# A change to a kernel

A Trainium2 kernel in Tile for eight cores. Each change is traced through the code before it is run; then its result is given, and at the end why.

## The inputs

From the reference program:

~~~python
D_MODEL = 1024
BATCH = 1
SEQ = 256
DEPTH = 4
GRID_W = 64
CTX_LEN = 256
N_MIXERS = 3
N_A = (DEPTH + 2) // 3
N_B = (DEPTH + 1) // 3
N_C = DEPTH // 3
SSM_EXPAND = 2
SSM_D_INNER = SSM_EXPAND * D_MODEL
SSM_HEAD_DIM = 64
SSM_HEADS = SSM_D_INNER // SSM_HEAD_DIM
SSM_STATE = 128
SSM_GROUPS = 8
SSM_CONV = 5
SSM_CHUNK = 128
SSM_BC_DIM = SSM_GROUPS * SSM_STATE
SSM_CONV_DIM = SSM_D_INNER + 2 * SSM_BC_DIM
SSM_IN_DIM = SSM_D_INNER + SSM_CONV_DIM + 2 * SSM_HEADS
ATTN_HEADS = 16
ATTN_KV_HEADS = 4
ATTN_HEAD_DIM = 64
ATTN_WIDTH = ATTN_HEADS * ATTN_HEAD_DIM
ATTN_KV_WIDTH = ATTN_KV_HEADS * ATTN_HEAD_DIM
ATTN_IN_DIM = ATTN_WIDTH + 2 * ATTN_KV_WIDTH + ATTN_WIDTH
ATTN_Q_BLOCK = 128
ROPE_THETA = 10000.0
POOL_WIDTH = 2 * D_MODEL
POOL_WINDOWS = (2, 4, 8, 16)
POOL_GROUPS = len(POOL_WINDOWS)
POOL_GROUP_DIM = POOL_WIDTH // POOL_GROUPS
DEEPNORM_ALPHA = (2 * DEPTH) ** 0.25
DEEPNORM_BETA = (8 * DEPTH) ** -0.25
LN_EPS = 1e-5
RMS_EPS = 1e-6
F32 = jnp.float32
~~~

The reference program's inputs, by name, type and shape, before any split over the cores:

~~~text
x: bfloat16 [1, 256, 1024]
c: bfloat16 [1, 1024]
ctx: bfloat16 [1, 256, 1024]
c_ctx: bfloat16 [1024]
mod_w: bfloat16 [4, 1024, 3072]
mod_b: bfloat16 [4, 3072]
ln_g: bfloat16 [4, 1024]
ln_b: bfloat16 [4, 1024]
ssm_w_in: bfloat16 [2, 1024, 6208]
ssm_conv_w: bfloat16 [2, 5, 4096]
ssm_conv_b: bfloat16 [2, 4096]
ssm_dt_bias: bfloat16 [2, 2, 32]
ssm_a_log: bfloat16 [2, 2, 32]
ssm_d: bfloat16 [2, 32]
ssm_norm_g: bfloat16 [2, 2048]
ssm_w_out: bfloat16 [2, 2048, 1024]
attn_w_in: bfloat16 [1, 1024, 2560]
attn_q_norm: bfloat16 [1, 64]
attn_k_norm: bfloat16 [1, 64]
attn_w_out: bfloat16 [1, 1024, 1024]
pool_w_in: bfloat16 [1, 1024, 4096]
pool_group_w: bfloat16 [1, 4, 512, 512]
pool_scale: bfloat16 [1, 2048]
pool_w_out: bfloat16 [1, 2048, 1024]
~~~

## The kernel

This version passes the check below. Parts that the changes do not touch are left out, as marked.

~~~python
import math
import ml_dtypes
import numpy as np
import concourse.bass as bass
from concourse import mybir
BF = mybir.dt.bfloat16
F32 = mybir.dt.float32
I32 = mybir.dt.int32
HF = mybir.dt.float16
FR = mybir.dt.float32r
ALU = mybir.AluOpType
ACTF = mybir.ActivationFunctionType
AX = mybir.AxisListType
G8 = [list(range(8))]
ALL = ("core_a", "core_b", "hbm")
ALPHA = 8.0 ** 0.25
LN_EPS = 1e-5
RMS_EPS = 1e-6
XS = 2.0 ** -7
CS = 2.0 ** -5
YS = XS * CS
NEG = -1e30
# ... lines 23 to 35 left out
def _constants():
# ... lines 37 to 54 left out
    cols = np.tile(np.arange(64), 4).astype(np.float32)
    ang = np.concatenate([rows[:, None] * inv, cols[:, None] * inv], axis=-1)
    cos, sin = np.cos(ang), np.sin(ang)
    cs = np.concatenate([cos, cos, -sin, sin], axis=1).astype(np.float32)
    cs = cs.reshape(2, 128, 128).transpose(1, 0, 2).copy()
    bf = ml_dtypes.bfloat16
    return sq.astype(bf), pool.astype(bf), cs
def kernel(tc, ins, outs):
    nc = tc.nc
    V, S, P, T = nc.vector, nc.scalar, nc.gpsimd, nc.tensor
# ... lines 65 to 72 left out
    with (
        tc.sbuf_pool(name="const", bufs=1) as cp,
        tc.sbuf_pool(name="work", bufs=2) as wp,
        tc.psum_pool(name="ps", bufs=8) as pp,
        tc.tile_pool(name="dr", bufs=1, space=bass.MemoryType.DRAM) as dp,
    ):
        def ps(shape, dt=F32):
            return pp.tile(shape, dt, name="ps", tag="ps")
        alias = {"sqq": "th", "qn": "y2", "r1": "xp", "r2": "xc", "pu": "xc", "pl": "xp", "pr0": "E", "pr1": "E", "pr2": "M",
                 "pr3": "M", "pt0": "yg", "pt1": "tm", "gs": "zs", "qt": "EC", "qT": "xdt", "fr": "th", "fo": "hs", "yga": "cc", "u1": "dA"}
        nbufs = {"E": 2, "EC": 2, "M": 2, "Cs": 2, "xdt": 4, "xtl": 2, "hst": 4, "G": 2, "sm_": 2}
        def wk(shape, dt, name, s):
            tag = alias.get(name, name)
            return wp.tile(shape, dt, name=f"{name}_{s}", tag=f"{tag}{s}", bufs=nbufs.get(tag, 1))
        def load(out_, in_):
            return nc.sync.dma_start(out=out_, in_=in_)
        v1 = cp.tile([80, 128], BF, name="v1")
        load(v1[0:8, :], ins["c_ctx"].rearrange("(k p) -> k p", p=128))
        load(v1[8:16, :], ins["c"].rearrange("b (k p) -> (b k) p", p=128))
        load(v1[16:48, :], ins["ln_g"].rearrange("l (k p) -> (l k) p", p=128))
        load(v1[48:80, :], ins["ln_b"].rearrange("l (k p) -> (l k) p", p=128))
        sq = cp.tile([128, 6, 128], BF, name="sq")
        load(sq[:], sq_d[:, :, :])
        ident, mU, mL, nSL, nSU, ones = (sq[:, k, :] for k in range(6))
        mw0 = cp.tile([128, 8, 384], BF, name="mw0", tag="mw0")
        def mw_src(l):
            return ins["mod_w"][l].rearrange("(k p) n -> p k n", p=128)
        load(mw0[:], mw_src(0))
        xf = [cp.tile([128, 2, 1024], BF, name=f"xf{s}", tag=("bigB", "bigC")[s]) for s in range(2)]
        xin = [ins["ctx"][0], ins["x"][0]]
        load(xf[0][:], xin[0].rearrange("(c p) d -> p c d", p=128))
        v2 = cp.tile([96, 128], BF, name="v2")
        load(v2[:], ins["mod_b"].rearrange("l (k p) -> (l k) p", p=128))
        wm = [cp.tile([128, 8, 768], BF, name="wm0", tag="wm0"), None]
        wda = [cp.tile([128, 8, 64], BF, name=f"wda{l}") for l in range(2)]
        def load_ssm(l):
            w = ins["ssm_w_in"][l].rearrange("(k p) n -> p k n", p=128)
            load(wm[l][:, :, 256:512], w[:, :, bass.ds(pid * 256 + 2048, 256)])
            load(wda[l][:], w[:, :, 6144:6208])
            load(wm[l][:, :, 512:640], w[:, :, bass.ds(pid * 128 + 4096, 128)])
            load(wm[l][:, :, 640:768], w[:, :, bass.ds(pid * 128 + 5120, 128)])
            load(wm[l][:, :, 0:256], w[:, :, bass.ds(pid * 256, 256)])
        v3 = cp.tile([46, 128], BF, name="v3")
        brow = cp.tile([1, 2, 4, 128], BF, name="brow")
        cw, cb = ins["ssm_conv_w"].rearrange("l k c -> (l k) c"), ins["ssm_conv_b"]
        load(v3[0:20, :], cw[:, bass.ds(pid * 256, 256)].rearrange("k (i p) -> k i p", p=128))
        load(v3[20:30, :], cw[:, bass.ds(pid * 128 + 2048, 128)])
        load(v3[30:40, :], cw[:, bass.ds(pid * 128 + 3072, 128)])
        load(v3[40:44, :], ins["ssm_norm_g"].rearrange("l (k p) -> (l k) p", p=128))
        load(v3[44:46, :], ins["pool_scale"].rearrange("l (k p) -> (l k) p", p=128))
        load_ssm(0)
        load(xf[1][:], xin[1].rearrange("(c p) d -> p c d", p=128))
        xrow = cp.tile([64, 1024], BF, name="xrow")
# ... lines 126 to 131 left out
        dtb_b = cp.tile([128, 16], BF, name="dtb_b")
        load(dtb_b[:], ins["ssm_dt_bias"][:, :, :].flatten().partition_broadcast(128))
        alog_b = cp.tile([128, 16], BF, name="alog_b")
        load(alog_b[:], ins["ssm_a_log"][:, :, :].flatten().partition_broadcast(128))
        dsk_b = cp.tile([128, 2, 2], BF, name="dsk_b")
        for h in range(2):
            load(dsk_b[64 * h:64 * h + 64, :, :], ins["ssm_d"][:, h::2].partition_broadcast(64))
        mw12 = cp.tile([128, 2, 8, 384], BF, name="mw12", tag="bigA")
        load(mw12[:, 0], mw_src(1))
        load(mw12[:, 1], mw_src(2))
        mw3 = cp.tile([128, 8, 384], BF, name="mw3", tag="bigD")
        load(mw3[:], mw_src(3))
        wso = [cp.tile([128, 2, 1024], BF, name="wso0", tag="wso0"), None]
        def load_sso(l):
            load(wso[l][:], ins["ssm_w_out"][l].rearrange("(k p) n -> p k n", p=128))
        load_sso(0)
        gq_b = cp.tile([128, 2, 64], BF, name="gq_b")
        load(gq_b[:, 0, :], ins["attn_q_norm"][0].partition_broadcast(128))
        load(gq_b[:, 1, :], ins["attn_k_norm"][0].partition_broadcast(128))
        cs = cp.tile([128, 2, 128], F32, name="cs")
        load(cs[:], cs_d[:, :, :])
        wqkv = cp.tile([128, 8, 256], BF, name="wqkv")
        wg = cp.tile([128, 8, 128], BF, name="wg")
        aw = ins["attn_w_in"][0].rearrange("(k p) n -> p k n", p=128)
        load(wqkv[:, :, 0:128], aw[:, :, bass.ds(pid * 128, 128)])
        load(wqkv[:, :, 128:192], aw[:, :, bass.ds(grp * 64 + 1024, 64)])
        load(wqkv[:, :, 192:256], aw[:, :, bass.ds(grp * 64 + 1280, 64)])
        load(wg[:], aw[:, :, bass.ds(pid * 128 + 1536, 128)])
        wao = cp.tile([128, 1, 1024], BF, name="wao")
        load(wao[:, 0, :], ins["attn_w_out"][0])
        wpz = cp.tile([128, 8, 256], BF, name="wpz", tag="bigD")
        pw = ins["pool_w_in"][0].rearrange("(k p) n -> p k n", p=128)
        load(wpz[:], pw[:, :, bass.ds(pid * 256 + 2048, 256)])
        pmat = cp.tile([128, 2, 256], BF, name="pmat")
        load(pmat[:], pool_d[bass.ds(grp, 1), :, :, :].rearrange("a p c t -> p (a c) t"))
        gw = cp.tile([128, 4, 256], BF, name="gw")
        load(gw[:], ins["pool_group_w"][0, 0].rearrange("(k p) n -> p k n", p=128))
        wpo = cp.tile([128, 2, 1024], BF, name="wpo")
        load(wpo[:], ins["pool_w_out"][0].rearrange("(k p) n -> p k n", p=128))
        def rsqrt(v, n, nm, s):
            y = wk([128, n], F32, "rsq_y" + nm, s)
            a = wk([128, n], F32, "rsq_a" + nm, s)
            V.tensor_scalar(out=y[:].bitcast(I32), in0=v.bitcast(I32), scalar1=-0.5, scalar2=float(0x5F3759DF), op0=ALU.mult, op1=ALU.add)
            for _ in range(2):
                V.tensor_tensor(out=a[:], in0=y[:], in1=y[:], op=ALU.mult)
                V.scalar_tensor_tensor(out=a[:], in0=a[:], scalar=-0.5, in1=v, op0=ALU.mult, op1=ALU.mult)
                V.scalar_tensor_tensor(out=y[:], in0=a[:], scalar=1.5, in1=y[:], op0=ALU.add, op1=ALU.mult)
            return y
        def bc_in(ap, n):
            return ap.unsqueeze(len(ap.shape)).to_broadcast(list(ap.shape) + [n])
        def bc_mid(ap, n):
            return ap.unsqueeze(1).to_broadcast([ap.shape[0], n] + list(ap.shape[1:]))
        def columns(rows, n, nm, dt=F32):
            t_ps = ps([128, n], BF)
            T.transpose(t_ps[:], rows[0:n, :], ident[0:n, 0:n])
            t = cp.tile([128, n], dt, name=nm)
            V.tensor_copy(t[:], t_ps[:])
            return t
        v1t = columns(v1, 80, "v1t")
        th0 = cp.tile([128, 16], F32, name="th0")
        S.activation(th0[:], v1t[:, 0:16], ACTF.Tanh, scale=0.5)
        sc2 = cp.tile([128, 16], F32, name="sc2")
        V.scalar_tensor_tensor(out=sc2[:], in0=th0[:], scalar=1.0, in1=v1t[:, 0:16], op0=ALU.add, op1=ALU.mult)
        sc = cp.tile([128, 2, 8], HF, name="sc")
        V.tensor_scalar(out=sc[:].rearrange("p s k -> p (s k)"), in0=sc2[:], scalar1=0.5, scalar2=None, op0=ALU.mult)
        lng = v1t[:, 16:48].rearrange("p (l k) -> p l k", l=4)
        lnb = v1t[:, 48:80].rearrange("p (l k) -> p l k", l=4)
        msrc = [cp.tile([128, 1, 6], F32, name="msrc0"), cp.tile([128, 3, 6], F32, name="msrc1")]
        mdst = [cp.tile([128, 8, 1, 6], F32, name="mdst0"), cp.tile([128, 8, 3, 6], F32, name="mdst1")]
        mod = [None] * 4
        def mod_mm(w, dst):
            m_ps = ps([128, 3, 2])
            for ct in range(3):
                for k in range(8):
                    T.matmul(m_ps[:, ct, :], lhsT=w[:, k, ct * 128:(ct + 1) * 128], rhs=sc[:, :, k], start=(k == 0), stop=(k == 7))
            V.tensor_copy(dst, m_ps[:].rearrange("p a b -> p (a b)"))
        def mod_ag(j):
            src, dst = msrc[j], mdst[j]
            with tc.collective(replica_groups=G8, shared_outs=[dst[:]], sems=1) as cc:
                (recv,) = cc.sems
                inc = cc.remote_dma_broadcast_einops(
                    dst[:].rearrange("p r l f -> p r (l f)"), src[:].rearrange("p l f -> p (l f)"), remote_sem=recv, repeat="R p f -> S p R f")
                cc.wait_inc(recv, inc, acquire=[dst[:]])
# ... lines 215 to 217 left out
        def mod_fin(l):
            j, q = (0, 0) if l == 0 else (1, l - 1)
            m = cp.tile([128, 24, 2], F32, name=f"mod{l}")
            V.tensor_tensor(
                out=m[:].rearrange("p (r t) s -> p r t s", r=8),
                in0=mdst[j][:, :, q, :].rearrange("p r (t s) -> p r t s", t=3),
                in1=bc_in(v2t[:, 24 * l:24 * l + 24].rearrange("p (r t) -> p r t", r=8), 2), op=ALU.add)
            mod[l] = m
        AB = [None] * 5
        GATE = [None] * 4
        def make_ab(l):
            m = mod[l]
            A = cp.tile([128, 8, 2], F32, name=f"A{l}")
            V.tensor_scalar(out=A[:], in0=m[:, 8:16, :], scalar1=1.0, scalar2=None, op0=ALU.add)
            g = cp.tile([128, 8, 2], F32, name=f"gate{l}")
            V.tensor_scalar(out=g[:], in0=m[:, 16:24, :], scalar1=0.5 if l == 1 else 1.0, scalar2=None, op0=ALU.mult)
            if l == 0:
                B = m[:, 0:8, :]
            else:
                Bt = cp.tile([128, 8, 2], F32, name=f"B{l}")
                V.tensor_tensor(out=Bt[:], in0=bc_in(lnb[:, l - 1, :], 2), in1=A[:], op=ALU.mult)
                V.tensor_tensor(out=Bt[:], in0=Bt[:], in1=m[:, 0:8, :], op=ALU.add)
                V.tensor_tensor(out=A[:], in0=A[:], in1=bc_in(lng[:, l - 1, :], 2), op=ALU.mult)
                B = Bt[:]
            AB[l] = (A[:], B)
            GATE[l] = g
        xT = [[None, None], [None, None]]
        def x_transposes(s):
            for q in range(2):
                t = ps([128, 4, 256], BF)
                for k in range(4):
                    for c in range(2):
                        T.transpose(t[:, k, 128 * c:128 * c + 128], xf[s][:, c, (4 * q + k) * 128:(4 * q + k + 1) * 128], ident)
                xT[s][q] = t
        x_transposes(0)
        v3t = columns(v3, 46, "v3t")
        cwt = cp.tile([128, 40], F32, name="cwt")
        V.tensor_scalar(out=cwt[:], in0=v3t[:, 0:40], scalar1=0.5, scalar2=None, op0=ALU.mult)
        diag = []
        for l in range(2):
            d = cp.tile([128, 4, 5, 128], BF, name=f"diag{l}", tag=("diag0", "mw0")[l])
            diag.append(d)
        def make_diag(l):
            for i in range(4):
                for k in range(5):
                    row = 2 * (5 * l + k) + i if i < 2 else 20 + 10 * (i - 2) + 5 * l + k
                    V.tensor_scalar(out=diag[l][:, i, k, :], in0=ident, scalar1=cwt[:, row:row + 1], scalar2=None, op0=ALU.mult)
        make_diag(0)
        m16 = cp.tile([128, 2, 128], HF, name="m16")
        V.tensor_copy(m16[:], sq[:, 1:3, :])
        id16t = cp.tile([128, 128], HF, name="id16")
        V.tensor_copy(id16t[:], ident)
        id16 = id16t[:]
        sqr = cp.tile([128, 3, 128], FR, name="sqr")
        V.tensor_copy(sqr[:, 0, :], ident)
        V.tensor_copy(sqr[:, 1, :], ones)
        V.tensor_scalar(out=sqr[:, 2, :], in0=ones, scalar1=1.0 / 1024.0, scalar2=None, op0=ALU.mult)
        identr, onesr, meanr = (sqr[:, i, :] for i in range(3))
        halfrow = cp.tile([1, 256], BF, name="halfrow")
        V.memset(halfrow[:], 0.5)
        na = cp.tile([128, 2, 8], F32, name="na")
        S.activation(na[:].rearrange("p l d -> p (l d)"), alog_b[:], ACTF.Exp)
        dtb = cp.tile([128, 2, 8], F32, name="dtb")
        V.tensor_copy(dtb[:].rearrange("p l d -> p (l d)"), dtb_b[:])
        dsk = cp.tile([128, 4], F32, name="dsk")
        V.tensor_scalar(out=dsk[:], in0=dsk_b[:].rearrange("p l i -> p (l i)"), scalar1=YS, scalar2=None, op0=ALU.mult)
        ddiag = cp.tile([128, 4, 128], BF, name="ddiag")
        for j in range(4):
            V.tensor_scalar(out=ddiag[:, j, :], in0=ident, scalar1=dsk[:, j:j + 1], scalar2=None, op0=ALU.mult)
        wdt = [None, None]
        def make_wdt(l):
            w = cp.tile([128, 8, 2, 4], BF, name=f"wdt{l}")
            V.tensor_copy(w[:], wda[l][:].rearrange("p k (d h) -> p k d h", d=2)[:, :, :, bass.ds(pidv * 4, 4)])
            wdt[l] = w
        make_wdt(0)
        mod_fin(0)
        make_ab(0)
        H = [None, None]
        def send_h0(s):
            A, B = AB[0]
            h = wk([128, 8, 256], HF, "H", s)
            for q in range(2):
                for k in range(4):
                    kk = 4 * q + k
                    if q == 0:
                        S.activation(h[:, kk, :], xT[s][q][:, k, :], ACTF.Identity, scale=A[:, kk, s:s + 1], bias=B[:, kk, s:s + 1])
                    else:
                        V.tensor_scalar(out=h[:, kk, :], in0=xT[s][q][:, k, :], scalar1=A[:, kk, s:s + 1], scalar2=B[:, kk, s:s + 1], op0=ALU.mult, op1=ALU.add)
            H[s] = h[:].rearrange("p k t -> p t k")
        send_h0(0)
        x_transposes(1)
        send_h0(1)
        x_ps = ps([128, 8, 64], BF)
        for k in range(8):
            T.transpose(x_ps[:, k, :], xrow[:, k * 128:(k + 1) * 128], ident[0:64, 0:64])
        xa = [None, None]
        for s in range(2):
            xa[s] = wk([128, 8, 32], F32, "xa", s)
            S.mul(xa[s][:], x_ps[:, :, 32 * s:32 * s + 32], ALPHA)
        ghs = cp.tile([128, 4], F32, name="ghs")
        V.tensor_scalar(out=ghs[:], in0=v3t[:, 40:44], scalar1=0.5 / YS, scalar2=None, op0=ALU.mult)
        gh = cp.tile([128, 2], F32, name="gh")
        V.tensor_scalar(out=gh[:], in0=v3t[:, 44:46], scalar1=0.5, scalar2=None, op0=ALU.mult)
        alg = cp.tile([128, 4, 8], F32, name="alg")
        alb = cp.tile([128, 4, 8], F32, name="alb")
        V.tensor_scalar(out=alg[:], in0=lng, scalar1=ALPHA, scalar2=None, op0=ALU.mult)
        V.tensor_scalar(out=alb[:], in0=lnb, scalar1=ALPHA, scalar2=None, op0=ALU.mult)
        wso0r = cp.tile([128, 2, 1024], FR, name="wso0r")
        def fin_sso(l):
            for j in range(2):
                S.mul((wso0r if l == 0 else wso[l])[:, j, :], wso[l][:, j, :], ghs[:, 2 * l + j:2 * l + j + 1])
        def late_mods():
            mod_mm(mw12[:, 0], msrc[1][:, 0, :])
            mod_mm(mw12[:, 1], msrc[1][:, 1, :])
            mod_mm(mw3, msrc[1][:, 2, :])
            mod_ag(1)
            wm[1] = cp.tile([128, 8, 768], BF, name="wm1", tag="bigA")
            load_ssm(1)
        def late_consts():
            for l in range(1, 4):
                mod_fin(l)
                make_ab(l)
            make_diag(1)
            make_wdt(1)
            for j in range(2):
                S.mul(wpo[:, j, :], wpo[:, j, :], gh[:, j:j + 1])
            gq = cp.tile([128, 3, 64], F32, name="gq")
            V.tensor_copy(gq[:, 0:2, :], bc_mid(gq_b[:, 0, :], 2))
            V.tensor_copy(gq[:, 2, :], gq_b[:, 1, :])
            rc1 = cp.tile([128, 2, 3, 64], F32, name="rc1")
            rs1 = cp.tile([128, 2, 3, 64], F32, name="rs1")
            for c in range(2):
                P.tensor_tensor(out=rc1[:, c], in0=gq[:], in1=bc_mid(cs[:, c, 0:64], 3), op=ALU.mult)
                P.tensor_tensor(out=rs1[:, c, :, 0:32], in0=gq[:, :, 32:64], in1=bc_mid(cs[:, c, 64:96], 3), op=ALU.mult)
                P.tensor_tensor(out=rs1[:, c, :, 32:64], in0=gq[:, :, 0:32], in1=bc_mid(cs[:, c, 96:128], 3), op=ALU.mult)
            return gq, rc1, rs1
        def rhs(h, k):
            return h[:, :, k]
        def lhs(h, k, c):
            return h[:, 128 * c:128 * c + 128, k]
        def proj_pair(h, w, c0, n=2):
            t = ps([128, n, 256])
            for i in range(n):
                for k in range(8):
                    T.matmul(t[:, i, :], lhsT=w[:, k, c0 + 128 * i:c0 + 128 * i + 128], rhs=rhs(h, k), start=(k == 0), stop=(k == 7))
            return t
        def silu2(src, n, nm, s):
            th = wk([128, 2, 256], F32, "th", s)[:, 0:n]
            S.activation(th, src[:], ACTF.Tanh, scale=0.5)
            o = wk([128, n, 256], HF, nm, s)
            V.scalar_tensor_tensor(out=o[:], in0=th, scalar=1.0, in1=src[:], op0=ALU.add, op1=ALU.mult)
            return o
        def out_send(l, s, y, kt, w, ss):
            F = 288 if ss is not None else 256
            XD = FR if l == 0 else BF
            src = wk([128, 8, F], XD, "src", s)
            sv = src[:].rearrange("p s (a t) -> p a s t", t=32)
            if ss is not None:
                S.copy(sv[:, 8], ss[:].rearrange("p (s t) -> p s t", t=32))
            for pr in range(4):
                o_ps = ps([128, 2, 256])
                for i in range(2):
                    dt_ = 2 * pr + i
                    for k in range(kt):
                        T.matmul(o_ps[:, i, :], lhsT=w[:, k, dt_ * 128:(dt_ + 1) * 128], rhs=y[:, k, :], start=(k == 0), stop=(k == kt - 1))
                    e_in = o_ps[:, i, :].rearrange("p (s t) -> p s t", t=32)
                    g = GATE[l][:, dt_, s:s + 1]
                    if pr % 2 == 0 or i == 0:
                        S.mul(sv[:, dt_], e_in, g)
                    else:
                        V.tensor_scalar(out=sv[:, dt_], in0=e_in, scalar1=g, scalar2=None, op0=ALU.mult)
                if pr % 2 == 1 and pr < 3:
                    yield 0.4 * kt, 0.0
            rc = cp.tile([128, 8, F], XD, name=f"rc{s}", tag=("bigB", "bigC")[s])
            with tc.collective(replica_groups=G8, shared_outs=[rc[:]], sems=1) as cc:
                (recv,) = cc.sems
                inc = cc.remote_dma_broadcast_einops(rc[:], src[:], remote_sem=recv, rearrange="R p S f -> S p R f")
                cc.wait_inc(recv, inc, acquire=[rc[:]])
            yield 0.4 * kt, (6.0 if l == 0 else 4.0)
            idm = identr if l == 0 else ident
            ry = None
            if ss is not None:
                s2 = ps([128, 32])
                for r in range(8):
                    T.matmul(s2[:], lhsT=idm, rhs=rc[:, r, 256:288], start=(r == 0), stop=(r == 7))
            sm = ps([128, 256])
            for r in range(8):
                T.matmul(sm[:], lhsT=idm, rhs=rc[:, r, 0:256], start=(r == 0), stop=(r == 7))
            smv = sm[:].rearrange("p (k t) -> p k t", t=32)
            us = wk([128, 2, 8, 32], FR, "us", s)
            u = us[:, 0]
            if ss is not None:
                vv = wk([128, 32], F32, "vv", s)
                V.tensor_scalar(out=vv[:], in0=s2[:], scalar1=1.0 / (8192.0 * YS * YS), scalar2=RMS_EPS, op0=ALU.mult, op1=ALU.add)
                ry = rsqrt(vv[:], 32, "n", s)
                u1 = wk([128, 8, 32], F32, "u1", s)
                V.tensor_tensor(out=u1[:], in0=smv, in1=bc_mid(ry[:], 8), op=ALU.mult)
                V.tensor_tensor(out=u, in0=u1[:], in1=xa[s][:], op=ALU.add)
            else:
                V.tensor_tensor(out=u, in0=smv, in1=xa[s][:], op=ALU.add)
            S.square(us[:, 1], u)
            yield 2.2, (2.0 if ss is not None else 1.4)
            st = ps([128, 2, 32])
            for k in range(8):
                T.matmul(st[:, 0, :], lhsT=meanr, rhs=us[:, 0, k, :], start=(k == 0), stop=(k == 7))
            for k in range(8):
                T.matmul(st[:, 1, :], lhsT=meanr, rhs=us[:, 1, k, :], start=(k == 0), stop=(k == 7))
            msq = wk([128, 32], F32, "msq", s)
            S.square(msq[:], st[:, 0, :])
            var = wk([128, 32], F32, "var", s)
            V.scalar_tensor_tensor(out=var[:], in0=st[:, 1, :], scalar=LN_EPS, in1=msq[:], op0=ALU.add, op1=ALU.subtract)
            d = wk([128, 8, 32], F32, "d", s)
            V.tensor_tensor(out=d[:], in0=u, in1=bc_mid(st[:, 0, :], 8), op=ALU.subtract)
            A, B = AB[l + 1] if l < 3 else (None, None)
            dA = wk([128, 8, 32], F32, "dA", s)
            Acol = A[:, :, s] if l < 3 else lng[:, 3, :]
            Bcol = B[:, :, s] if l < 3 else lnb[:, 3, :]
            V.tensor_tensor(out=dA[:], in0=d[:], in1=bc_in(Acol, 32), op=ALU.mult)
            rl = rsqrt(var[:], 32, "n", s)
            V.tensor_tensor(out=dA[:], in0=dA[:], in1=bc_mid(rl[:], 8), op=ALU.mult)
            if l == 3:
                fo = wk([128, 8, 32], BF, "fo", s)
                V.tensor_tensor(out=fo[:], in0=dA[:], in1=bc_in(Bcol, 32), op=ALU.add)
                final(fo)
                return
            hs = wk([128, 32, 8], HF, "hs", s)
            V.tensor_tensor(out=hs[:].rearrange("p t k -> p k t"), in0=dA[:], in1=bc_in(Bcol, 32), op=ALU.add)
            h = wk([128, 256, 8], HF, "H", s)
            with tc.collective(replica_groups=G8, shared_outs=[h[:]], sems=1) as cc:
# ... lines 447 to 450 left out
            H[s] = h[:]
            if l < 2 or s == 1:
                xn = wk([128, 8, 32], F32, "xa", s)
                P.tensor_tensor(out=d[:], in0=d[:], in1=bc_mid(rl[:], 8), op=ALU.mult)
                P.tensor_tensor(out=d[:], in0=d[:], in1=bc_in(alg[:, l, :], 32), op=ALU.mult)
                P.tensor_tensor(out=xn[:], in0=d[:], in1=bc_in(alb[:, l, :], 32), op=ALU.add)
                xa[s] = xn
            yield 1.0, 8.0
        Hst = {}
        def mamba(l, j, s, full=True):
            h = H[s]
            W = wm[j]
            nt = 4 if full else 3
            xp = wk([128, 4, 260], HF, "xp", s)
            P.memset(xp[:, :, 0:2], 0.0)
# ... lines 466 to 468 left out
            yield 2.6, 0.0
            d_ps = ps([128, 2, 8])
            for c in range(2):
                for k in range(8):
                    T.matmul(d_ps[:, c, :], lhsT=lhs(h, k, c), rhs=wdt[j][:, k].rearrange("p d h -> p (d h)"), start=(k == 0), stop=(k == 7))
            xd = wk([128, 2, 8], F32, "xd", s)
            V.tensor_tensor(out=xd[:], in0=d_ps[:], in1=bc_mid(dtb[:, j, :], 2), op=ALU.add)
            ab = wk([128, 2, 8], F32, "ab", s)
            V.scalar_tensor_tensor(out=ab[:], in0=xd[:], scalar=-1.0, in1=xd[:], op0=ALU.mult, op1=ALU.max)
            e = wk([128, 2, 8], F32, "e", s)
            S.activation(e[:], ab[:], ACTF.Exp, scale=-1.0)
            q = wk([128, 2, 8], F32, "q", s)
            V.tensor_scalar(out=q[:], in0=e[:], scalar1=2.0, scalar2=None, op0=ALU.add)
            V.reciprocal(q[:], q[:])
            w0 = wk([128, 2, 8], F32, "w0", s)
            V.scalar_tensor_tensor(out=w0[:], in0=e[:], scalar=2.0, in1=q[:], op0=ALU.mult, op1=ALU.mult)
            E0 = wk([128, 2, 8], F32, "E0", s)
            S.activation(E0[:], w0[:], ACTF.Exp)
            na_ = wk([128, 2, 8], F32, "na_", s)
            V.scalar_tensor_tensor(out=na_[:], in0=e[:], scalar=1.0, in1=E0[:], op0=ALU.add, op1=ALU.subtract)
            nb_ = wk([128, 2, 8], F32, "nb_", s)
            V.scalar_tensor_tensor(out=nb_[:], in0=e[:], scalar=1.0, in1=E0[:], op0=ALU.add, op1=ALU.add)
            V.reciprocal(nb_[:], nb_[:])
            V.scalar_tensor_tensor(out=na_[:], in0=na_[:], scalar=2.0, in1=nb_[:], op0=ALU.mult, op1=ALU.mult)
            V.tensor_tensor(out=w0[:], in0=w0[:], in1=na_[:], op=ALU.add)
            dt = wk([128, 2, 8], F32, "dt", s)
            V.scalar_tensor_tensor(out=dt[:], in0=xd[:], scalar=0.0, in1=w0[:], op0=ALU.max, op1=ALU.add)
# ... lines 496 to 523 left out
            def decay(d, idx, c):
                inter = s == 1 or idx == 1
                def cum(t, first):
                    for hh in range(4):
                        T.matmul(t[:, 128 * hh:128 * hh + 128], lhsT=dta[:, 0, c, 4 * d + hh:4 * d + hh + 1].to_broadcast([128, 128]), rhs=m16[:, d, :], start=first, stop=first, skip_group_check=True)
# ... lines 529 to 532 left out
                E = wk([128, 4, 128], HF, "E", s)
                S.activation(E[:].rearrange("p h l -> p (h l)"), e_ps[:], ACTF.Exp)
                EC = None
                if inter:
                    c_ps = ps([128, 512])
                    cum(c_ps, True)
                    EC = wk([128, 4, 128], HF, "EC", s)
# ... lines 540 to 549 left out
            if full:
# ... lines 551 to 556 left out
                G = wk([128, 2, 128], HF, "G", s)
# ... lines 558 to 568 left out
            for n_, (d, idx, c) in enumerate(its):
# ... lines 570 to 572 left out
                E, EC = dec[n_]
# ... lines 574 to 577 left out
                if full:
                    M = wk([128, 4, 128], HF, "M", s)
# ... lines 580 to 594 left out
                if full:
                    for hh in range(4):
                        T.matmul(yp[64 * (hh % 2):64 * (hh % 2) + 64, hh // 2, c * 128:(c + 1) * 128], lhsT=xdt[:, hh, :], rhs=M[:, hh, :], start=False, stop=False, skip_group_check=True)
                    if inter:
                        Cs = wk([128, 4, 128], HF, "Cs", s)
                        V.tensor_tensor(out=Cs[:], in0=EC[:], in1=bc_mid(cc_[:, c * 128:(c + 1) * 128], 4), op=ALU.mult)
                        for hh in range(4):
                            T.matmul(yp[64 * (hh % 2):64 * (hh % 2) + 64, hh // 2, c * 128:(c + 1) * 128], lhsT=hb[:, hh, :], rhs=Cs[:, hh, :], start=False, stop=False, skip_group_check=True)
                yield 0.8, 0.6
            if s == 0:
                Hready.add(j)
            if not full:
                return
            yg = wk([128, 2, 256], FR if l == 0 else BF, "yg", s)
            V.tensor_tensor(out=yg[:], in0=yp[:], in1=zs[:], op=ALU.mult)
            y2 = wk([128, 2, 256], FR, "y2", s)
            S.square(y2[:], yg[:])
            yield 0.0, 1.4
            ss = ps([128, 256])
            for i in range(2):
                T.matmul(ss[:], lhsT=onesr, rhs=y2[:, i, :], start=(i == 0), stop=(i == 1))
            yield from out_send(l, s, yg, 2, wso0r if l == 0 else wso[1], ss)
        KT = cp.tile([128, 512], HF, name="KT")
        Vv = cp.tile([128, 4, 64], BF, name="Vv")
        def attn(s):
            h = H[s]
            while "rope" not in late:
                yield None
            gq, rc1, rs1 = late["rope"]
            t_ps = ps([128, 2, 256])
            for c in range(2):
                for k in range(8):
                    T.matmul(t_ps[:, c, :], lhsT=lhs(h, k, c), rhs=wqkv[:, k, :], start=(k == 0), stop=(k == 7))
            qk_ps = t_ps[:, :, 0:192]
            sqq = wk([128, 2, 192], F32, "sqq", s)
            S.square(sqq[:], qk_ps)
            ssq = wk([128, 6], F32, "ssq", s)
            V.tensor_reduce(out=ssq[:], in_=sqq[:].rearrange("p c (h e) -> p (c h) e", e=64), axis=AX.X, op=ALU.add)
            V.tensor_scalar(out=ssq[:], in0=ssq[:], scalar1=1.0 / 64.0, scalar2=RMS_EPS, op0=ALU.mult, op1=ALU.add)
            rq = rsqrt(ssq[:], 6, "q", s)
            S.copy(Vv[:, 2 * s:2 * s + 2, :], t_ps[:, :, 192:256])
            qn = wk([128, 2, 3, 64], F32, "qn", s)
            V.tensor_tensor(out=qn[:], in0=qk_ps.rearrange("p c (h e) -> p c h e", e=64), in1=bc_in(rq[:].rearrange("p (c h) -> p c h", c=2), 64), op=ALU.mult)
            qt = wk([128, 2, 4, 64], HF, "qt", s)
            if s == 0:
                V.tensor_tensor(out=qt[:, :, 0:3, :], in0=qn[:], in1=bc_mid(gq[:], 2), op=ALU.mult)
            else:
                r1 = wk([128, 6, 64], F32, "r1", s)
                r2 = wk([128, 6, 64], F32, "r2", s)
# ... lines 644 to 648 left out
                V.tensor_tensor(out=r1[:], in0=qf, in1=c1, op=ALU.mult)
                V.tensor_tensor(out=qt[:, :, 0:3, :], in0=r1[:].rearrange("p (c h) e -> p c h e", c=2), in1=r2[:].rearrange("p (c h) e -> p c h e", c=2), op=ALU.add)
            S.copy(qt[:, :, 3, :], qt[:, :, 2, :])
            yield 2.6, 0.0
            g_ps = proj_pair(h, wg, 0, 1)
            gs = silu2(g_ps, 1, "gs", s)
            yield 1.3, 5.0
            q_ps = ps([128, 2, 256], HF)
            qf2 = qt[:].rearrange("p c h e -> p c (h e)")
            for i in range(2):
# ... lines 659 to 663 left out
            if s == 0:
                KVready.add(0)
            yield 0.4, 0.5
            nk = 256 * (s + 1)
# ... lines 668 to 677 left out
            def score(n_):
                hd, c = its[n_]
                s_ps = ps([128, 512])
                T.matmul(s_ps[:, 0:nk], lhsT=qT[64 * hd:64 * hd + 64, c * 128:(c + 1) * 128], rhs=KT[64 * hd:64 * hd + 64, 0:nk], start=True, stop=True)
                V.tensor_reduce(out=nm[:, n_:n_ + 1], in_=s_ps[:, 0:nk], axis=AX.X, op=ALU.max, negate=True)
                V.tensor_scalar(out=nm2[:, n_:n_ + 1], in0=nm[:, n_:n_ + 1], scalar1=0.125, scalar2=None, op0=ALU.mult)
                pr = wk([128, 512], HF, f"pr{n_}", s)
                S.activation(pr[:, 0:nk], s_ps[:, 0:nk], ACTF.Exp, bias=nm2[:, n_:n_ + 1], scale=0.125, accum_out=sume[:, n_:n_ + 1])
                prs.append(pr)
# ... lines 687 to 710 left out
        def poolm(s):
# ... lines 712 to 729 left out
            for pr in range(2):
# ... lines 731 to 735 left out
                if pr == 0:
                    V.tensor_copy(pl[:, 0:2, :], p_ps[:])
                else:
                    S.copy(pl[:, 2:4, :], p_ps[:])
            yield 1.4, 0.8
            m_ps = ps([128, 2, 256])
            for o in range(2):
                for i in range(4):
# ... lines 744 to 746 left out
            yield 1.4, 0.8
            yield from out_send(2, s, yg, 2, wpo, None)
        def final(fo):
            f_ps = ps([32, 1024], BF)
            for k in range(8):
                T.transpose(f_ps[:, k * 128:(k + 1) * 128], fo[:, k, :], ident)
            fr = wk([32, 1024], BF, "fr", 1)
            V.tensor_copy(fr[:, 0:512], f_ps[:, 0:512])
            S.copy(fr[:, 512:1024], f_ps[:, 512:1024])
            fd = dp.tile([256, 1024], BF, name="fd")
# ... lines 757 to 763 left out
        def stream(s):
            yield from mamba(0, 0, s)
            yield from attn(s)
            yield from poolm(s)
            if s == 0:
                yield from mamba(3, 1, 0, full=False)
            else:
                yield from mamba(3, 1, 1)
        def merge(gens):
            now = 0.0
            ready = [0.0, 0.0]
            live = [0, 1]
            while live:
                s = min(live, key=lambda i: (max(ready[i], now), i))
                step = next(gens[s], 0)
                if step is None:
                    s = live[(live.index(s) + 1) % len(live)]
                    step = next(gens[s], 0)
                if step == 0:
                    live.remove(s)
                elif step is not None:
                    pe, lat = step
                    now = max(now, ready[s]) + pe
                    ready[s] = now + lat
                yield s, now
        with tc.manual_schedule(engines={mybir.EngineType.PE}):
            fin_sso(0)
            gens = [stream(0), stream(1)]
            n_steps = 0
            for _ in merge(gens):
                n_steps += 1
                if n_steps == 6:
                    late_mods()
                if n_steps == 14:
                    late["rope"] = late_consts()
                if "wpu" not in late and n_steps >= 24:
                    late["wpu"] = cp.tile([128, 8, 512], BF, name="wpu", tag="wm0")
                    load(late["wpu"][:], pw[:, :, bass.ds(grp * 512, 512)])
                    wso[1] = cp.tile([128, 2, 1024], BF, name="wso1", tag="wso0")
                    load_sso(1)
                    fin_sso(1)
~~~

## The check

Each version is built for the chip and then run in the instruction-level simulator with its race detector on. The run must end, and the outputs must be finite and agree with the reference within bounds. A version can fail by a data race, a semaphore race, a deadlock, NaN or inf, wrong values, a read of memory that it has not written, or a refusal by the build. The simulator fills memory that was never written with NaN and refuses most reads of bytes that still belong to an earlier tile. Tile gives a tile its slot at its first write; tiles of one tag take their slots in the order in which the code first writes them, while other ready work may be reordered; a deadlock over slots is found when the kernel is built.

## Change 1, to the kernel above

~~~diff
--- before.py
+++ after.py
@@ -86,6 +86,10 @@
             return wp.tile(shape, dt, name=f"{name}_{s}", tag=f"{tag}{s}", bufs=nbufs.get(tag, 1))
         def load(out_, in_):
             return nc.sync.dma_start(out=out_, in_=in_)
+        mw0 = cp.tile([128, 8, 384], BF, name="mw0", tag="mw0")
+        def mw_src(l):
+            return ins["mod_w"][l].rearrange("(k p) n -> p k n", p=128)
+        load(mw0[:], mw_src(0))
         v1 = cp.tile([80, 128], BF, name="v1")
         load(v1[0:8, :], ins["c_ctx"].rearrange("(k p) -> k p", p=128))
         load(v1[8:16, :], ins["c"].rearrange("b (k p) -> (b k) p", p=128))
@@ -94,10 +98,6 @@
         sq = cp.tile([128, 6, 128], BF, name="sq")
         load(sq[:], sq_d[:, :, :])
         ident, mU, mL, nSL, nSU, ones = (sq[:, k, :] for k in range(6))
-        mw0 = cp.tile([128, 8, 384], BF, name="mw0", tag="mw0")
-        def mw_src(l):
-            return ins["mod_w"][l].rearrange("(k p) n -> p k n", p=128)
-        load(mw0[:], mw_src(0))
         xf = [cp.tile([128, 2, 1024], BF, name=f"xf{s}", tag=("bigB", "bigC")[s]) for s in range(2)]
         xin = [ins["ctx"][0], ins["x"][0]]
         load(xf[0][:], xin[0].rearrange("(c p) d -> p c d", p=128))
@@ -168,14 +168,14 @@
         load(gw[:], ins["pool_group_w"][0, 0].rearrange("(k p) n -> p k n", p=128))
         wpo = cp.tile([128, 2, 1024], BF, name="wpo")
         load(wpo[:], ins["pool_w_out"][0].rearrange("(k p) n -> p k n", p=128))
-        def rsqrt(v, n, nm, s):
+        def rsqrt(v, n, nm, s, eng):
             y = wk([128, n], F32, "rsq_y" + nm, s)
             a = wk([128, n], F32, "rsq_a" + nm, s)
-            V.tensor_scalar(out=y[:].bitcast(I32), in0=v.bitcast(I32), scalar1=-0.5, scalar2=float(0x5F3759DF), op0=ALU.mult, op1=ALU.add)
+            eng.tensor_scalar(out=y[:].bitcast(I32), in0=v.bitcast(I32), scalar1=-0.5, scalar2=float(0x5F3759DF), op0=ALU.mult, op1=ALU.add)
             for _ in range(2):
-                V.tensor_tensor(out=a[:], in0=y[:], in1=y[:], op=ALU.mult)
-                V.scalar_tensor_tensor(out=a[:], in0=a[:], scalar=-0.5, in1=v, op0=ALU.mult, op1=ALU.mult)
-                V.scalar_tensor_tensor(out=y[:], in0=a[:], scalar=1.5, in1=y[:], op0=ALU.add, op1=ALU.mult)
+                eng.tensor_tensor(out=a[:], in0=y[:], in1=y[:], op=ALU.mult)
+                eng.scalar_tensor_tensor(out=a[:], in0=a[:], scalar=-0.5, in1=v, op0=ALU.mult, op1=ALU.mult)
+                eng.scalar_tensor_tensor(out=y[:], in0=a[:], scalar=1.5, in1=y[:], op0=ALU.add, op1=ALU.mult)
             return y
         def bc_in(ap, n):
             return ap.unsqueeze(len(ap.shape)).to_broadcast(list(ap.shape) + [n])
@@ -257,12 +257,12 @@
         for l in range(2):
             d = cp.tile([128, 4, 5, 128], BF, name=f"diag{l}", tag=("diag0", "mw0")[l])
             diag.append(d)
-        def make_diag(l):
+        def make_diag(l, eng):
             for i in range(4):
                 for k in range(5):
                     row = 2 * (5 * l + k) + i if i < 2 else 20 + 10 * (i - 2) + 5 * l + k
-                    V.tensor_scalar(out=diag[l][:, i, k, :], in0=ident, scalar1=cwt[:, row:row + 1], scalar2=None, op0=ALU.mult)
-        make_diag(0)
+                    eng.tensor_scalar(out=diag[l][:, i, k, :], in0=ident, scalar1=cwt[:, row:row + 1], scalar2=None, op0=ALU.mult)
+        make_diag(1, P)
         m16 = cp.tile([128, 2, 128], HF, name="m16")
         V.tensor_copy(m16[:], sq[:, 1:3, :])
         id16t = cp.tile([128, 128], HF, name="id16")
@@ -279,6 +279,8 @@
         S.activation(na[:].rearrange("p l d -> p (l d)"), alog_b[:], ACTF.Exp)
         dtb = cp.tile([128, 2, 8], F32, name="dtb")
         V.tensor_copy(dtb[:].rearrange("p l d -> p (l d)"), dtb_b[:])
+        mod_fin(0)
+        make_ab(0)
         dsk = cp.tile([128, 4], F32, name="dsk")
         V.tensor_scalar(out=dsk[:], in0=dsk_b[:].rearrange("p l i -> p (l i)"), scalar1=YS, scalar2=None, op0=ALU.mult)
         ddiag = cp.tile([128, 4, 128], BF, name="ddiag")
@@ -290,8 +292,6 @@
             V.tensor_copy(w[:], wda[l][:].rearrange("p k (d h) -> p k d h", d=2)[:, :, :, bass.ds(pidv * 4, 4)])
             wdt[l] = w
         make_wdt(0)
-        mod_fin(0)
-        make_ab(0)
         H = [None, None]
         def send_h0(s):
             A, B = AB[0]
@@ -299,12 +299,13 @@
             for q in range(2):
                 for k in range(4):
                     kk = 4 * q + k
-                    if q == 0:
+                    if k == 3 or (q == 0 and k == 1):
                         S.activation(h[:, kk, :], xT[s][q][:, k, :], ACTF.Identity, scale=A[:, kk, s:s + 1], bias=B[:, kk, s:s + 1])
                     else:
                         V.tensor_scalar(out=h[:, kk, :], in0=xT[s][q][:, k, :], scalar1=A[:, kk, s:s + 1], scalar2=B[:, kk, s:s + 1], op0=ALU.mult, op1=ALU.add)
             H[s] = h[:].rearrange("p k t -> p t k")
         send_h0(0)
+        make_diag(0, V)
         x_transposes(1)
         send_h0(1)
         x_ps = ps([128, 8, 64], BF)
@@ -325,7 +326,8 @@
         wso0r = cp.tile([128, 2, 1024], FR, name="wso0r")
         def fin_sso(l):
             for j in range(2):
-                S.mul((wso0r if l == 0 else wso[l])[:, j, :], wso[l][:, j, :], ghs[:, 2 * l + j:2 * l + j + 1])
+                for q in range(2):
+                    S.mul((wso0r if l == 0 else wso[l])[:, j, 512 * q:512 * q + 512], wso[l][:, j, 512 * q:512 * q + 512], ghs[:, 2 * l + j:2 * l + j + 1])
         def late_mods():
             mod_mm(mw12[:, 0], msrc[1][:, 0, :])
             mod_mm(mw12[:, 1], msrc[1][:, 1, :])
@@ -337,10 +339,10 @@
             for l in range(1, 4):
                 mod_fin(l)
                 make_ab(l)
-            make_diag(1)
             make_wdt(1)
             for j in range(2):
-                S.mul(wpo[:, j, :], wpo[:, j, :], gh[:, j:j + 1])
+                for q in range(2):
+                    S.mul(wpo[:, j, 512 * q:512 * q + 512], wpo[:, j, 512 * q:512 * q + 512], gh[:, j:j + 1])
             gq = cp.tile([128, 3, 64], F32, name="gq")
             V.tensor_copy(gq[:, 0:2, :], bc_mid(gq_b[:, 0, :], 2))
             V.tensor_copy(gq[:, 2, :], gq_b[:, 1, :])
@@ -380,6 +382,8 @@
                     dt_ = 2 * pr + i
                     for k in range(kt):
                         T.matmul(o_ps[:, i, :], lhsT=w[:, k, dt_ * 128:(dt_ + 1) * 128], rhs=y[:, k, :], start=(k == 0), stop=(k == kt - 1))
+                for i in range(2):
+                    dt_ = 2 * pr + i
                     e_in = o_ps[:, i, :].rearrange("p (s t) -> p s t", t=32)
                     g = GATE[l][:, dt_, s:s + 1]
                     if pr % 2 == 0 or i == 0:
@@ -393,6 +397,7 @@
                 (recv,) = cc.sems
                 inc = cc.remote_dma_broadcast_einops(rc[:], src[:], remote_sem=recv, rearrange="R p S f -> S p R f")
                 cc.wait_inc(recv, inc, acquire=[rc[:]])
+            urgent[s] = True
             yield 0.4 * kt, (6.0 if l == 0 else 4.0)
             idm = identr if l == 0 else ident
             ry = None
@@ -408,8 +413,8 @@
             u = us[:, 0]
             if ss is not None:
                 vv = wk([128, 32], F32, "vv", s)
-                V.tensor_scalar(out=vv[:], in0=s2[:], scalar1=1.0 / (8192.0 * YS * YS), scalar2=RMS_EPS, op0=ALU.mult, op1=ALU.add)
-                ry = rsqrt(vv[:], 32, "n", s)
+                S.activation(vv[:], s2[:], ACTF.Copy, scale=1.0 / (8192.0 * YS * YS), bias=RMS_EPS)
+                ry = rsqrt(vv[:], 32, "n", s, P)
                 u1 = wk([128, 8, 32], F32, "u1", s)
                 V.tensor_tensor(out=u1[:], in0=smv, in1=bc_mid(ry[:], 8), op=ALU.mult)
                 V.tensor_tensor(out=u, in0=u1[:], in1=xa[s][:], op=ALU.add)
@@ -417,23 +422,23 @@
                 V.tensor_tensor(out=u, in0=smv, in1=xa[s][:], op=ALU.add)
             S.square(us[:, 1], u)
             yield 2.2, (2.0 if ss is not None else 1.4)
-            st = ps([128, 2, 32])
-            for k in range(8):
-                T.matmul(st[:, 0, :], lhsT=meanr, rhs=us[:, 0, k, :], start=(k == 0), stop=(k == 7))
-            for k in range(8):
-                T.matmul(st[:, 1, :], lhsT=meanr, rhs=us[:, 1, k, :], start=(k == 0), stop=(k == 7))
+            st = ps([128, 2, 4, 32])
+            for k in range(2):
+                T.matmul(st[:], lhsT=meanr, rhs=us[:, :, 4 * k:4 * k + 4, :], start=(k == 0), stop=(k == 1))
+            m = wk([128, 2, 32], F32, "m", s)
+            V.tensor_reduce(out=m[:], in_=st[:].rearrange("p q k t -> p q t k"), axis=AX.X, op=ALU.add)
             msq = wk([128, 32], F32, "msq", s)
-            S.square(msq[:], st[:, 0, :])
+            P.tensor_tensor(out=msq[:], in0=m[:, 0, :], in1=m[:, 0, :], op=ALU.mult)
             var = wk([128, 32], F32, "var", s)
-            V.scalar_tensor_tensor(out=var[:], in0=st[:, 1, :], scalar=LN_EPS, in1=msq[:], op0=ALU.add, op1=ALU.subtract)
+            P.scalar_tensor_tensor(out=var[:], in0=m[:, 1, :], scalar=LN_EPS, in1=msq[:], op0=ALU.add, op1=ALU.subtract)
             d = wk([128, 8, 32], F32, "d", s)
-            V.tensor_tensor(out=d[:], in0=u, in1=bc_mid(st[:, 0, :], 8), op=ALU.subtract)
+            V.tensor_tensor(out=d[:], in0=u, in1=bc_mid(m[:, 0, :], 8), op=ALU.subtract)
             A, B = AB[l + 1] if l < 3 else (None, None)
             dA = wk([128, 8, 32], F32, "dA", s)
             Acol = A[:, :, s] if l < 3 else lng[:, 3, :]
             Bcol = B[:, :, s] if l < 3 else lnb[:, 3, :]
             V.tensor_tensor(out=dA[:], in0=d[:], in1=bc_in(Acol, 32), op=ALU.mult)
-            rl = rsqrt(var[:], 32, "n", s)
+            rl = rsqrt(var[:], 32, "n", s, P)
             V.tensor_tensor(out=dA[:], in0=dA[:], in1=bc_mid(rl[:], 8), op=ALU.mult)
             if l == 3:
                 fo = wk([128, 8, 32], BF, "fo", s)
@@ -455,7 +460,9 @@
                 P.tensor_tensor(out=d[:], in0=d[:], in1=bc_in(alg[:, l, :], 32), op=ALU.mult)
                 P.tensor_tensor(out=xn[:], in0=d[:], in1=bc_in(alb[:, l, :], 32), op=ALU.add)
                 xa[s] = xn
-            yield 1.0, 8.0
+            urgent[s] = False
+            stage[s] = l + 1
+            yield 0.5, 8.0
         Hst = {}
         def mamba(l, j, s, full=True):
             h = H[s]
@@ -631,7 +638,7 @@
             ssq = wk([128, 6], F32, "ssq", s)
             V.tensor_reduce(out=ssq[:], in_=sqq[:].rearrange("p c (h e) -> p (c h) e", e=64), axis=AX.X, op=ALU.add)
             V.tensor_scalar(out=ssq[:], in0=ssq[:], scalar1=1.0 / 64.0, scalar2=RMS_EPS, op0=ALU.mult, op1=ALU.add)
-            rq = rsqrt(ssq[:], 6, "q", s)
+            rq = rsqrt(ssq[:], 6, "q", s, V)
             S.copy(Vv[:, 2 * s:2 * s + 2, :], t_ps[:, :, 192:256])
             qn = wk([128, 2, 3, 64], F32, "qn", s)
             V.tensor_tensor(out=qn[:], in0=qk_ps.rearrange("p c (h e) -> p c h e", e=64), in1=bc_in(rq[:].rearrange("p (c h) -> p c h", c=2), 64), op=ALU.mult)
@@ -769,12 +776,18 @@
                 yield from mamba(3, 1, 0, full=False)
             else:
                 yield from mamba(3, 1, 1)
+        stage = [0, 0]
+        urgent = [False, False]
         def merge(gens):
             now = 0.0
             ready = [0.0, 0.0]
             live = [0, 1]
             while live:
-                s = min(live, key=lambda i: (max(ready[i], now), i))
+                can = [i for i in live if ready[i] <= now]
+                if can:
+                    s = min(can, key=lambda i: (not urgent[i], stage[i], i))
+                else:
+                    s = min(live, key=lambda i: ready[i])
                 step = next(gens[s], 0)
                 if step is None:
                     s = live[(live.index(s) + 1) % len(live)]
@@ -787,14 +800,15 @@
                     ready[s] = now + lat
                 yield s, now
         with tc.manual_schedule(engines={mybir.EngineType.PE}):
-            fin_sso(0)
             gens = [stream(0), stream(1)]
             n_steps = 0
             for _ in merge(gens):
                 n_steps += 1
                 if n_steps == 6:
                     late_mods()
-                if n_steps == 14:
+                if n_steps == 9:
+                    fin_sso(0)
+                if n_steps == 18:
                     late["rope"] = late_consts()
                 if "wpu" not in late and n_steps >= 24:
                     late["wpu"] = cp.tile([128, 8, 512], BF, name="wpu", tag="wm0")
~~~

### Trace

1. Hunks in order.
 - The `mw0` tile, `mw_src` and its load move ahead of `v1`.
 - `rsqrt` and `make_diag` take an engine. `make_diag(1, P)` replaces the early `make_diag(0)`, writing `diag[1]` in tag `mw0`. `make_diag(0, V)` moves behind `send_h0(0)`.
 - `mod_fin(0)` and `make_ab(0)` move up.
 - `send_h0` splits each PSUM bank between S and V.
 - `fin_sso` and the `wpo` scaling work in halves of 512 columns.
 - `make_diag(1)` leaves `late_consts`.
 - `out_send` issues both matmul groups before the evacuations, builds `vv` on S, runs both its `rsqrt` calls on P, makes `st` [128,2,4,32] and adds tile `m`.
 - `urgent` and `stage` steer `merge`. `fin_sso(0)` goes to step 9 and `late_consts` from step 14 to 18.

2. The `mw0` load. The tile and source need only `cp` and `ins`, and `load` stands above. Later `mw_src(1)` calls find the name defined. This closes at once.

3. `make_diag(1, P)`: does it overwrite `mw0` before its matmuls read it? `diag[1]` has tag `("diag0", "mw0")[l]`, so one slot serves both. `mod_fin(0)` needs `mdst[0]`, and the only unprinted place after `mod_ag` and before `mod_fin` is lines 215 to 217. The call that reads `mw0` is therefore not printed, and its exact text is not guessed. `make_diag` stands after those lines, so any read there is traced earlier and Tile makes the new first write wait for it. The operands are `ident` and `cwt`, both in SBUF, and `cwt` is written by V just above. GpSimd's ban on PSUM is not met.

4. `make_diag(0, V)` after `send_h0(0)`: the first conv use lies in `mamba`, run by `merge` much later. `mod_fin(0)` reads `mdst[0]` and `v2t`, both already needed at the old place, and none of the tiles it jumped over (`dsk`, `ddiag`, `wdt`) feeds it.

5. `send_h0` bank sharing. `xT[s][q]` is [128,4,256] BF, 2048 bytes, one bank. S and V now both read it. Trip q=0: k=0 V, k=1 S, k=2 V, k=3 S; q=1: k=0..2 V, k=3 S. Could two reads collide? The Trainium skill's PSUM page counts two engines reading one bank and quadrant as a collision. Tile orders same-bank accesses of two engines within a tensor, so waits separate them. All eight `h[:, kk, :]` are still written.

6. Halves: `512*q:512*q+512` for q=0,1 covers 0 to 1023 with no overlap. `wpo` and `wso[1]` are scaled in place once per column.

7. `o_ps`: [128,2,256] F32 fills one bank. Group i=0 ends with `stop` before group i=1 starts. The i=1 start clears the bank's bits but not data, and nothing adds to i=0 afterwards. `dt_` is recomputed in the second loop, so each evacuation keeps its own gate and destination.

8. `vv`: `S.activation(vv[:], s2[:], ACTF.Copy, scale=..., bias=RMS_EPS)` gives scale·in+bias, as the ScalarE page defines ACTIVATE, with immediates. S may read PSUM.

9. `rsqrt` on P. `vv` and `var` are SBUF tiles. The integer seed is mult then add with int32 views; the Trainium skill's GPSIMD page says the ordinary elementwise path computes in fp32, as VectorE does, so the seed keeps its meaning. Cross-core reads do not arise: every operand stays in its own partition. The slot `rsq_yn` is reused: `ry` is read by `u1`, which precedes `us`, `st`, `m`, `var` and hence `rl`. No cycle forms.

10. `st`: trip k=0 takes `us[:, :, 0:4, :]`, start; trip k=1 takes 4:8, stop. Each writes 2·4·32 = 256 fp32, 1 KiB, in one bank. `st[q,j,t]` is the sum of blocks j and j+4 over 1024. The reduce over `p q t k` adds j=0..3, so all eight blocks enter: `m[:,0]` is the mean, `m[:,1]` the mean square. `var` = (m1 + eps) − m0², as before. `us` halves 0 and 1 are written by V and S before. P reads `m`, not `st`, so the PSUM ban holds. `m` takes 256 bytes per stream; tags `m0` and `m1` clash with no printed tag.

11. `fin_sso(0)` after step 9: could `out_send(0, ...)` read `wso0r` first? Printed yields of stream 0 before `out_send`: one after the projections, four in the loop, one after `y2`. Six yields put `out_send` in its seventh step. If no other yield existed and stream 1 returned None until `Hready`, the count would go: 1 s0, 2 s0, 3 s1, 4 to 6 s0, 7 s0 (yield 0.0, 1.4), 8 s1, 9 s0. That reaches the weights in step 9, before `fin_sso(0)`. So the margin hangs on the unprinted lines ahead of `out_send`.

12. Correction to step 11: that count assumes that no yield stands in those lines. The one `yield 2.6, 0.0` matches one pair (one block costs 1.3 at `wg`), while `W` still has to give further blocks, and the conv is still to come. Those blocks are not among the printed lines before the loop, so their PE work falls in unprinted lines and would plausibly be stepped too. Each such yield adds a step to both streams; one or two move the read past 9. No printed line shows the early read.

13. `late_consts` after step 18: `A, B = AB[l + 1]` unpacks None if reached first. It comes three stream-0 yields after `out_send` begins, one of them with latency 6.0, in which stream 1 takes further steps. With about three hidden yields, stream 0 reaches it at its thirteenth step and stream 1 has by then taken several steps of its own, so it likely comes after step 18. `attn` waits with `while "rope" not in late`, and steps on which both streams give None still raise `n_steps`, so no endless loop arises.

14. `merge`: `stage` and `urgent` are bound before any generator runs. A blocked choice falls to the other stream. `wpu` at step 24 reuses `wm0` after both streams' first-layer projections. `wso1` follows `fin_sso(0)`. Live PSUM tiles, chiefly one `yp` per stream plus short ones, stay under eight in the printed lines.

15. Weighing: no certain fault stands. The riskiest new access is the read of `wso0r` in `out_send`, with `AB[1]` next to it. They are covered by `if n_steps == 9: fin_sso(0)` and step 18 provided that the unprinted projections yield, which is likely. A pass is expected; otherwise an early read or a build refusal would come first.

Verdict before the run: it passes the check (chance of passing: 76 in 100).

### Result

The version was refused by the build.

~~~text
ValueError: I-1081: Engine Pool is invalid for TensorScalarPtr instruction. Must be DVE. A scalar_tensor_tensor runs only on the Vector engine (DVE), and the compiler refuses the program. Use nc.vector.scalar_tensor_tensor
~~~

## Trying a fix

The message refuses Pool for a TensorScalarPtr instruction and names scalar_tensor_tensor, which runs only on DVE. Change 1 lets `rsqrt` take `eng`, and `out_send` passes P for both `ry` and `rl`. Each call goes twice round the loop with two `eng.scalar_tensor_tensor` lines, so four refused instructions per call. `P.scalar_tensor_tensor` for `var` is the same slip. The `rq` call passes V and is allowed. Step 9 weighed the seed's arithmetic and the partitions, but not this instruction's engine. A repair that keeps this work on Pool has to supply the same values through forms Pool may run: tensor_tensor plus tensor_scalar with immediates. Splitting the operations inside `rsqrt` and at `var` keeps the statistics on Pool; passing V instead would undo that aim. No other scalar_tensor_tensor in the printed lines is issued on P.

~~~diff
--- before.py
+++ after.py
@@ -175,6 +175,7 @@
             for _ in range(2):
                 eng.tensor_tensor(out=a[:], in0=y[:], in1=y[:], op=ALU.mult)
-                eng.scalar_tensor_tensor(out=a[:], in0=a[:], scalar=-0.5, in1=v, op0=ALU.mult, op1=ALU.mult)
-                eng.scalar_tensor_tensor(out=y[:], in0=a[:], scalar=1.5, in1=y[:], op0=ALU.add, op1=ALU.mult)
+                eng.tensor_tensor(out=a[:], in0=a[:], in1=v, op=ALU.mult)
+                eng.tensor_scalar(out=a[:], in0=a[:], scalar1=-0.5, scalar2=1.5, op0=ALU.mult, op1=ALU.add)
+                eng.tensor_tensor(out=y[:], in0=a[:], in1=y[:], op=ALU.mult)
             return y
         def bc_in(ap, n):
@@ -431,5 +432,6 @@
             P.tensor_tensor(out=msq[:], in0=m[:, 0, :], in1=m[:, 0, :], op=ALU.mult)
             var = wk([128, 32], F32, "var", s)
-            P.scalar_tensor_tensor(out=var[:], in0=m[:, 1, :], scalar=LN_EPS, in1=msq[:], op0=ALU.add, op1=ALU.subtract)
+            P.tensor_scalar(out=var[:], in0=m[:, 1, :], scalar1=LN_EPS, scalar2=None, op0=ALU.add)
+            P.tensor_tensor(out=var[:], in0=var[:], in1=msq[:], op=ALU.subtract)
             d = wk([128, 8, 32], F32, "d", s)
             V.tensor_tensor(out=d[:], in0=u, in1=bc_mid(m[:, 0, :], 8), op=ALU.subtract)
~~~

No printed scalar_tensor_tensor remains on Pool. The loop still gives y·(1.5 − 0.5·v·y²), and `var` is still m1 + eps − m0². No tile is added. What the refusal may have hidden is a rule against `tensor_scalar` with a column scalar on P in `make_diag(1, P)`, Pool's handling of the int32 seed, and the order of `fin_sso(0)` at step 9 and `late_consts` at 18 against their readers, which rests on unprinted yields. A pass is the likelier end. Chance of passing: 75 in 100.

The patched version passed the check.

The run confirms that no instruction on Pool is refused now, `tensor_scalar` with a column scalar in `make_diag(1, P)` included; the patched version was not run on a chip. The patch cures the fault and keeps the statistics on Pool. It gives up the fused form: each Newton pass has one instruction more, also for `rq` on V, and `var` has one more. Another place to mend is the engine passed to `rsqrt`, but then the `var` line needs its own repair too. The run tests neither edit alone.

## Why change 1 failed

The rule that decides the case is the builder's, given by its message: a `scalar_tensor_tensor` is accepted on the Vector engine only, whatever memory its operands lie in. Before the change `rsqrt` called `V` by name and the `var` line did too, so none of these instructions could reach Pool.

On a chip. The build refuses this version, so no program exists and nothing reaches a chip.

The trace in hindsight. Step 9 went wrong. It tested "`rsqrt` on P" for the seed's arithmetic, cross-core reads and slot reuse, and took for granted that every method called through `eng` may run on Pool. Step 10 did the same for `var`, with "P reads `m`, not `st`, so the PSUM ban holds": memory was checked, the instruction was not. The printed code gave the warning: before the change every printed `scalar_tensor_tensor` is on V, while the printed compute calls on P are only `memset` and `tensor_tensor`. That alone proves no ban, but it marks a new pair of engine and instruction that needed a rule. `tensor_scalar` on P is another such pair, and the build of the patched version accepted it.

Step 11 counted `fin_sso(0)` as possibly late, step 12 left its order open, and step 13 estimated hidden yields for `late_consts`. The patched version leaves both placements unchanged and passes, so neither was a fault. Step 15 was wrong to say that no certain fault stands and to expect a pass: the `scalar_tensor_tensor` calls on Pool were a certain fault, in printed lines. Step 10's count of 2·4·32 = 256 fp32 in one bank holds.

To carry over. When a helper gains an engine parameter, or a call moves from V to P, check each instruction in it against what that engine accepts, separately from operand memory; `scalar_tensor_tensor` is accepted on the Vector engine only.
